# A change to a kernel

A Trainium2 kernel in Tile. Each change is traced through the code before it is run; then its result is given, and at the end why.

## The inputs

From the reference program:

~~~python
D_MODEL = 1024
BATCH = 1
SEQ = 256
DEPTH = 1
N_HEADS_A = 8
N_KV_HEADS_A = 2
HEAD_DIM_A = 64
IDX_HEADS = 8
IDX_DIM = 64
TOPK_MAX = 256
Q_BLOCK = 128
CONV_CH = 512
CONV_WIDTH = 31
N_MEM = 256
MEM_HEADS = 4
MEM_HEAD_DIM = 128
N_BRANCHES = 3
N_GROUPS = 4
EXPERTS_PER_GROUP = 8
N_EXPERTS = N_GROUPS * EXPERTS_PER_GROUP
TOP_K_INNER = 2
D_FF_EXPERT = 256
ROPE_THETA = 10000.0
EPS = 1e-6
SPLIT_SIZES = (
    N_HEADS_A * HEAD_DIM_A,
    N_KV_HEADS_A * HEAD_DIM_A,
    N_KV_HEADS_A * HEAD_DIM_A,
    IDX_HEADS * IDX_DIM,
    IDX_DIM,
    IDX_HEADS,
    2 * CONV_CH,
    MEM_HEADS * MEM_HEAD_DIM,
    N_BRANCHES * D_MODEL,
)
IN_COLS = sum(SPLIT_SIZES)
DEPTH_2 = 2
HEAD_DIM = 64
MIX_WIDTH = D_MODEL
ATT_Q_HEADS = (MIX_WIDTH // 2) // HEAD_DIM
ATT_KV_HEADS = 2
ATT_GROUP = ATT_Q_HEADS // ATT_KV_HEADS
ATT_WIDTH = ATT_Q_HEADS * HEAD_DIM
ATT_KV_WIDTH = ATT_KV_HEADS * HEAD_DIM
WINDOW = 128
BLOCK = 128
RWKV_HEADS = (MIX_WIDTH // 4) // HEAD_DIM
N_MOD = 9
def setup_inputs(seed=0):
    out = dict(first_inputs(seed))
    for name, value in second_inputs(seed + 1).items():
        if name != "x":
            out[name + "_2"] = value
    return out
def setup_inputs(seed=0):
    import zlib
    import numpy as np
    out = dict(_drawn_inputs(seed))
    spreads = {}
    factors = {'b_gate': 8.0,
     'ln_b': 4.933,
     'g_mem': 3.443,
     'g_qm': 8.0,
     'g_km': 3.572,
     'b_re': 8.0,
     'att_q_gain_2': 7.604,
     'att_k_gain_2': 7.569,
     'att_sinks_2': 12.271,
     'rwkv_w_w2_2': 8.0,
     'rwkv_a0_2': 3.63,
     'rwkv_a_w2_2': 4.054,
     'rwkv_k_k_2': 2.67,
     'rwkv_gn_w_2': 3.482,
     'rwkv_gn_b_2': 21.868}
    for name, (base, spread) in spreads.items():
        noise = np.random.default_rng([zlib.crc32(name.encode()), seed]).standard_normal(out[name].shape)
        drawn = base * np.exp(spread * noise) if base else spread * noise
        out[name] = __import__('jax').numpy.asarray(drawn.astype(out[name].dtype))
    for name, factor in factors.items():
        out[name] = (out[name] * factor).astype(out[name].dtype)
    return out
~~~

## The kernel

This version passes the check below. Parts that the changes do not touch are left out, as marked.

~~~python
import math
from contextlib import ExitStack, contextmanager
import numpy as np
import concourse.bacc as bacc
import concourse.bass as bass
import concourse.tile as tile
from concourse import mybir
from concourse.bass_utils import run_bass_kernel_spmd
F32 = mybir.dt.float32
F32R = mybir.dt.float32r
I32 = mybir.dt.int32
AF = mybir.ActivationFunctionType
ALU = mybir.AluOpType
AX = mybir.AxisListType
PSUM = bass.MemoryType.PSUM
P = 128
D = 1024
KT = D // P
S = 256
NT = S // P
DFF = 2816
FT = DFF // P
EPS = 1e-6
GN_EPS = 64e-5
NEG = -1e30
GONE = -3e38
CAP = 32
CHUNK = 2048
BEHIND = 2000
TAPS = 1000
AHEAD = 300
B1P = 4
MXP = 1
NX = 4
LEAD = 2
AM = 1
ADA = 5
LATE = 0
AP = (0, 2)
MEM_SCALE = 128 ** -0.5
def _offsets(spec):
    off, at = {}, 0
    for name, n in spec:
        off[name] = (at, n)
        at += n
    return off, at
PV_SPEC = [("ones", 1), ("g_mix", 8), ("ident", 128), ("g_mem", 8), ("g_ffn", 8), ("b_gate", 24), ("conv_w", 124), ("conv_b", 4),
           ("ln_g", 4), ("ln_b", 4), ("c", 8)]
for _l in range(2):
    PV_SPEC += [(f"b_ada{_l}", 72), (f"g_ffn1{_l}", 8), (f"g_mix{_l}", 8), (f"g_ffn2{_l}", 8),
                (f"conv_w{_l}", 6), (f"mu{_l}", 8), (f"a0{_l}", 2), (f"k_k{_l}", 2), (f"k_a{_l}", 2),
                (f"r_k{_l}", 2), (f"gn_w{_l}", 2), (f"gn_b{_l}", 2)]
PV_OFF, PV_N = _offsets(PV_SPEC)
PV0 = 9
BV_SPEC = [("g_qa", 64), ("g_k3", 192), ("g_qm", 128), ("g_km", 128), ("b_r", 36)]
for _l in range(2):
    BV_SPEC += [(f"sinks{_l}", 8), (f"q_gain{_l}", 64), (f"k_gain{_l}", 64)]
BV_OFF, BV_N = _offsets(BV_SPEC)
CS_SPEC = [("rope", 256), ("bias", 512), ("tri", 256), ("blk", 128),
           ("iota", 32)]
CS_OFF, CS_N = _offsets(CS_SPEC)
def _constants():
    c = np.zeros((P, CS_N), np.float32)
    def put(name, a):
        o, n = CS_OFF[name]
        c[:, o : o + n] = np.asarray(a, np.float32).reshape(P, n)
# ... lines 67 to 81 left out
def _level_masks():
    p = np.arange(P)
    lv = []
    for l in range(7):
        s, t = p[:, None] >> l, p[None, :] >> l
        lv.append(((s >> 1) == (t >> 1)) & (s % 2 == 0) & (t % 2 == 1))
    return np.concatenate(lv, axis=1).astype(np.float32)
class Stream:
    def __init__(self, K, name, parts=1):
        self.parts = parts
        self.K, self.ap, self.at, self.live = K, K.aps[name], 0, None
    def raw(self):
        n = self.ap.shape[-1]
        t = self.K.wraw.tile([P, CHUNK], F32, tag="w", name=f"w{self.K.uid()}")
        for c in range(0, n, n // self.parts):
            self.K.nc.sync.dma_start(t[:, c : c + n // self.parts], self.ap[self.at][:, c : c + n // self.parts])
        self.parts = 1
        self.at += 1
        return t
    def split(self):
        n = self.ap.shape[-1]
        w = self.raw()
        out = []
        half = n // 2
        self.K.fill(1)
        for i in range(2):
            out.append(self.K.split(w[:, i * half : (i + 1) * half], half))
        return out
    def tiles(self):
        while True:
            for hi, lo in self.split():
                for j in range(hi.shape[-1] // P):
                    yield hi[:, j * P : (j + 1) * P], lo[:, j * P : (j + 1) * P]
class Kern:
    def __init__(self, ctx, tc, aps):
        self.ctx, self.tc, self.nc, self.aps = ctx, tc, tc.nc, aps
        self.n = 0
        self.filler = None
        self.px, self.bank = "", "pb"
        self.pool_split, self.nsplit = 0, 0
        self.bufs = {"sq": 2, "nt": 2, "adap": 1, "pa": 3, "pb": 1}
        nc = self.nc
        pool = lambda name, bufs, **k: ctx.enter_context(tc.tile_pool(name=name, bufs=bufs, **k))
        self.const = pool("const", 1)
        self.wraw = pool("wraw", 5)
        self.wsp = pool("wsp", 3)
        self.xp = pool("xp", 1)
        self.hp = pool("hp", 2)
        self.small = pool("small", 3)
        self.pmm = pool("pmm", 3, space=PSUM)
        self.paux = pool("paux", 4, space=PSUM)
        cs = self.const.tile([P, CS_N], F32, name="cs")
        pv = self.const.tile([P, PV_N], F32, name="pv")
        bv = self.const.tile([P, BV_N], F32, name="bv")
        nc.scalar.dma_start(pv[:, :PV0], aps["pv"][:, :PV0])
        self.cs_t, self.pv_t, self.bv_t = cs, pv, bv
        self.ident = self.PV("ident")
        self.ones = self.PV("ones")
        self.mod = [self.const.tile([P, 72], F32, name=f"mod{l}") for l in range(2)]
        self.ada_s = [Stream(self, f"w_ada{l}") for l in range(2)]
        self.mhalf = self.const.tile([P, 8], F32, name="mhalf")
        nc.gpsimd.memset(self.mhalf, -0.5)
    def uid(self):
        self.n += 1
        return self.n
    def C(self, name):
        o, n = CS_OFF[name]
        return self.cs_t[:, o : o + n]
    def PV(self, name):
        o, n = PV_OFF[name]
        return self.pv_t[:, o : o + n]
    def BV(self, name):
        o, n = BV_OFF[name]
        return self.bv_t[:, o : o + n]
    @contextmanager
    def on(self, name, bank):
        old = self.px, self.bank
        self.px, self.bank = name, bank
        yield
        self.px, self.bank = old
    def T(self, pool, shape, tag, dt=F32):
        if tag in ("g1", "g2", "b4", "ca", "cyt", "cy") or pool is self.small:
            tag = self.px + tag
        kw = {"bufs": self.bufs[tag]} if tag in self.bufs else {}
        return pool.tile(shape, dt, tag=tag, name=f"{tag}{self.uid()}", **kw)
    def S(self, n, tag="sm"):
        return self.T(self.small, [P, n], f"{tag}{n}")
    def mm(self):
        return self.T(self.pmm, [P, 512], "mm")
    def aux(self):
        return self.T(self.paux, [P, 512], self.bank)
    def split(self, w, n):
        hi = self.T(self.wsp, [P, CHUNK // 2], "wh", F32R)
        lo = self.T(self.wsp, [P, CHUNK // 2], "wl", F32R)
        self.nc.scalar.activation(hi[:, :n], w, AF.Copy)
        self.nsplit += 1
        eng = self.nc.gpsimd if self.pool_split and self.nsplit % self.pool_split == 0 else self.nc.vector
        eng.tensor_tensor(lo[:, :n], w, hi[:, :n].bitcast(F32), op=ALU.subtract)
        return hi[:, :n], lo[:, :n]
    def mm3(self, out, a, b, start, stop):
        nc = self.nc
        nc.tensor.matmul(out, a[0], b[0], start=start, stop=False)
        nc.tensor.matmul(out, a[0], b[1], start=False, stop=False)
        nc.tensor.matmul(out, a[1], b[0], start=False, stop=stop)
    def X(self):
        hi, lo = self.T(self.xp, [P, KT, S], "xh", F32R), self.T(self.xp, [P, KT, S], "xl", F32R)
        return [hi[:, k, :] for k in range(KT)], [lo[:, k, :] for k in range(KT)], (hi, lo)
    def fm(self, tiles, n, kts, X, consume, lead=False):
        for i in range(0, n, 2):
            if lead and i == 0:
# ... lines 192 to 202 left out
            consume(i, ps)
    def fm_raw(self, tiles, n, kts, X, consume):
        for i in range(0, n, 2):
            ps = [self.T(self.paux, [P, 512], "pa") if i % 4 == 0 else self.mm() for _ in range(2)]
            ps = [p[:, : S + 2] for p in ps]
            ws = [next(tiles) for _ in range(2 * kts)] if i < LEAD else None
            order = [(j, kt) for kt in range(kts) for j in range(2)] if ws else [(j, kt) for j in range(2) for kt in range(kts)]
            for j, kt in order:
                w = ws[j * kts + kt] if ws else next(tiles)
                self.mm3(ps[j], w, (X[0][kt], X[1][kt]), kt == 0, kt == kts - 1)
            consume(i, ps)
    def tm(self, stream, n, X, nchunk=2):
        ps = [self.mm()[:, :n] for _ in range(NT)]
        kt = 0
        for c in range(nchunk):
            for hi, lo in stream.split():
                for j in range(KT // nchunk // 2):
                    for tt in range(NT):
                        s = slice(tt * P, tt * P + P)
                        self.mm3(ps[tt], (X[0][kt][:, s], X[1][kt][:, s]),
                                 (hi[:, j * n : (j + 1) * n], lo[:, j * n : (j + 1) * n]), kt == 0, kt == KT - 1)
                    kt += 1
        return ps
    def rstd(self, ssq, n, scale, eps):
        t = self.S(n)
        r = self.S(n)
        self.nc.vector.tensor_scalar(t, ssq, scale, eps, op0=ALU.mult, op1=ALU.add)
        self.nc.gpsimd.tensor_tensor(r, t, self.mhalf[:, :n], op=ALU.pow)
        return r
    def tok_bc(self, r):
        ps = self.aux()[:, :S]
        for tt in range(NT):
            self.nc.tensor.matmul(ps[:, tt * P : tt * P + P], r[:, tt : tt + 1].to_broadcast([P, P]), self.ident,
                                  start=True, stop=True)
        return ps
    def tok_rstd(self, src, kts, scale, eps):
        ssq = [self.aux()[:, :1], self.mm()[:, :1]]
        with self.tc.high_priority(AHEAD):
            for kt in range(kts):
                sq = self.T(self.xp, [P, S], "sq")
                self.nc.scalar.activation(sq, src[:, kt, :], AF.Square)
                for tt in range(NT):
                    self.nc.tensor.matmul(ssq[tt], sq[:, tt * P : tt * P + P], self.ones,
                                          start=kt == 0, stop=kt == kts - 1)
        t = self.S(NT)
        r = self.S(NT)
        for tt in range(NT):
            self.nc.vector.tensor_scalar(t[:, tt : tt + 1], ssq[tt], scale, eps, op0=ALU.mult, op1=ALU.add)
        self.nc.gpsimd.tensor_tensor(r, t, self.mhalf[:, :NT], op=ALU.pow)
        return r
    def rms_stats(self, src, kts, scale, eps):
        return self.tok_bc(self.tok_rstd(src, kts, scale, eps))
    def scaled(self, sc, out, src, g, sh):
        nc = self.nc
        hi, lo = out
        with self.tc.high_priority(AHEAD):
            if sh is not None:
                s2 = sh.unsqueeze(2).to_broadcast([P, KT, 2])
                nc.scalar.copy(hi[:, :, S:], s2)
                nc.vector.tensor_sub(lo[:, :, S:], s2, hi[:, :, S:].bitcast(F32))
            for kt in range(KT):
                nc.scalar.activation(hi[:, kt, :S], src[:, kt, :], AF.Copy, scale=g[:, kt : kt + 1])
                nc.vector.scalar_tensor_tensor(lo[:, kt, :S], src[:, kt, :], g[:, kt : kt + 1], hi[:, kt, :S].bitcast(F32),
                                               op0=ALU.mult, op1=ALU.subtract)
        rb = self.T(sc, [P, S], "rb")
        nc.scalar.copy(rb, self.rms_stats(src, KT, 1.0 / D, EPS))
        return rb
    def norm(self, src, g, sh, X):
        nc = self.nc
        self.apply(src, g, sh, self.rms_stats(src, KT, 1.0 / D, EPS), X)
    def apply(self, src, g, sh, r, X):
        nc = self.nc
        for kt in range(KT):
            t = self.T(self.xp, [P, S], "nt")
            nc.vector.scalar_tensor_tensor(t, src[:, kt, :], g[:, kt : kt + 1], r, op0=ALU.mult, op1=ALU.mult)
            hi, lo = X[0][kt], X[1][kt]
            if sh is None:
                nc.scalar.activation(hi, t, AF.Copy)
                nc.vector.tensor_sub(lo, t, hi.bitcast(F32))
            else:
                s = sh[:, kt : kt + 1]
                nc.scalar.activation(hi, t, AF.Identity, bias=s, scale=1.0)
                nc.vector.scalar_tensor_tensor(lo, t, s, hi.bitcast(F32), op0=ALU.add, op1=ALU.subtract)
    def hilo(self, ps, hi, lo):
        self.nc.scalar.activation(hi, ps, AF.Copy)
        self.nc.vector.tensor_sub(lo, ps, hi.bitcast(F32))
    def rope_tables(self, pool, gain, heads, tag):
        nc = self.nc
        cg = self.T(pool, [P, NT, heads, 64], tag + "c")
        sg = self.T(pool, [P, NT, heads, 64], tag + "s")
        rope = self.C("rope").rearrange("p (t a b) -> p t a b", t=NT, a=4)
        g = gain.rearrange("p (h a b) -> p h a b", h=heads, a=2)
        for tt in range(NT):
            cv = cg[:, tt].rearrange("p h (a b) -> p h a b", a=2)
# ... lines 297 to 302 left out
        return cg, sg
    def rope(self, pool, src, cos, sin, heads, out):
        nc = self.nc
        t = self.T(pool, [P, heads, 64], "g2" if heads > 4 else "g1")
        nc.vector.tensor_tensor(out, src, cos, op=ALU.mult)
        nc.vector.tensor_tensor(t[:, :, 0:32], src[:, :, 32:64], sin[:, :, 0:32], op=ALU.mult)
        nc.vector.tensor_tensor(t[:, :, 32:64], src[:, :, 0:32], sin[:, :, 32:64], op=ALU.mult)
        nc.vector.tensor_add(out, out, t)
    def head_rms(self, pool, ps, heads, hd, out):
        nc = self.nc
        n = heads * hd
        sq = self.T(pool, [P, n], "g2")
        nc.scalar.activation(sq, ps, AF.Square)
        ssq = self.S(heads)
        nc.vector.reduce_sum(ssq, sq.rearrange("p (h d) -> p h d", h=heads), axis=AX.X)
        r = self.rstd(ssq, heads, 1.0 / hd, EPS)
        nc.vector.tensor_tensor(out, ps.rearrange("p (h d) -> p h d", h=heads),
                                r.unsqueeze(2).to_broadcast([P, heads, hd]), op=ALU.mult)
    def tposes(self, srcs):
        ps = self.aux()
        for i, s in enumerate(srcs):
            self.nc.tensor.transpose(ps[:, i * P : i * P + P], s, self.ident)
        return ps
    def pipe(self, units):
        live = []
        for u in units:
            next(u)
            live.append(u)
            if len(live) > 1:
                next(live.pop(0), None)
        for u in live:
            next(u, None)
    def softmax(self, s, sm, nkt, pT, t):
        nc = self.nc
        rc = self.S(2, "rc")
        nc.vector.reciprocal(rc, sm)
        nc.gpsimd.tensor_tensor(s, s, rc.unsqueeze(2).to_broadcast([P, 2, nkt * P]), op=ALU.mult)
        yield
        tp = self.tposes([s[:, a, kt * P : kt * P + P] for kt in range(nkt) for a in range(2)])
        tp = tp.rearrange("p (k a b) -> p k a b", k=2, a=2)
        for kt in range(nkt):
            nc.scalar.copy(pT[kt][:, :, t, :], tp[:, kt])
    def attention(self, pool, qT, kb, vtok, bias, sink, out_hi, out_lo):
        nc = self.nc
        def unit(tt, t, pT):
# ... lines 348 to 362 left out
            for a in range(2):
                nc.scalar.activation(s[:, a, :], s[:, a, :], AF.Exp, bias=nmx[:, a : a + 1], scale=1.0,
                                     accum_out=sm[:, a : a + 1])
            if sink is not None:
# ... lines 367 to 371 left out
            if t < 3:
                return
            po = self.aux()
            for kv in range(2):
                for kt in range(nkt):
                    nc.tensor.matmul(po[kv * 64 : kv * 64 + 64, :], vtok[:, kt, kv * 64 : kv * 64 + 64],
                                     pT[kt][:, kv].rearrange("p t q -> p (t q)"), start=kt == 0, stop=kt == nkt - 1)
            sl = slice(tt * P, tt * P + P)
            self.hilo(po.rearrange("p (t q) -> p t q", t=4), out_hi[:, :, sl], out_lo[:, :, sl])
        def units():
            for tt in range(NT):
                pT = [self.T(pool, [P, 2, 4, P], "b4") for _ in range(tt + 1)]
                for t in range(4):
                    yield unit(tt, t, pT)
        self.pipe(units())
    def block1(self):
        nc, aps = self.nc, self.aps
        with ExitStack() as es:
            self.bufs.update(dg1=3, dg2=3, db4=3, mg2=2, mb4=4, cg1=2, o8=4)
            sc = es.enter_context(self.tc.tile_pool(name="b1", bufs=1))
            o8 = lambda dt=F32: self.T(sc, [P, 2, 4, S], "o8", dt)
            xT = self.T(self.hp, [P, KT, S], "h")
            for q in range(2):
                nc.sync.dma_start(xT[:, 4 * q : 4 * q + 4, :], aps["xT"][:, 4 * q : 4 * q + 4, :])
            with self.tc.high_priority(-LATE):
                nc.scalar.dma_start(self.pv_t[:, PV0:], aps["pv"][:, PV0:])
                nc.scalar.dma_start(self.cs_t, aps["cs"])
                nc.scalar.dma_start(self.bv_t, aps["bv"])
            raw = [o8(F32R).rearrange("p a k s -> p (a k) s") for _ in range(2)]
            rb = self.scaled(sc, raw, xT, self.PV("g_mix"), None)
            raw = [[t[:, k, :] for k in range(KT)] for t in raw]
            X = self.X()
            self.apply(xT, self.PV("g_mix"), None, rb, X)
            self.ada_start()
            self.pool_split = B1P
            with self.on("c", "pb"):
                u = self.conv_glu(sc, raw, rb)
                mT = self.T(self.wraw, [P, KT, S], "w")
                nc.sync.dma_start(mT, aps["mT"])
                with self.tc.high_priority(-TAPS):
                    y = self.conv_taps(sc, u, self.T(self.hp, [P, KT, S], "h")[:, :4, :])
            with self.on("m", "pb"):
                hi, lo = (o8(F32R).rearrange("p a k s -> p (a k) s") for _ in range(2))
                M = [hi[:, k, :] for k in range(KT)], [lo[:, k, :] for k in range(KT)]
                with self.on("", "pb"):
                    self.norm(mT, self.PV("g_mem"), None, M)
            with self.on("d", "pa"):
                qiT, qaT, kba, kbi, va, wi = self.dsa_in(sc, X)
                oa = o8(F32R)
                bias = self.dsa_index(sc, qiT, kbi, wi)
                self.attention(sc, qaT, kba, va, bias, None, oa[:, 0], oa[:, 1])
            with self.on("m", "pb"):
                kmT, vm = self.memory_kv(sc, M)
                qmT = self.memory_q(sc, X)
            with self.on("c", "adap"):
                ob = o8(F32R)
                self.conv_norm(sc, y, ob)
            with self.on("m", "pb"):
                om = o8(F32R)
                self.memory_attention(sc, kmT, vm, qmT, om)
            self.pool_split = 0
            bg = self.half_vec(self.PV("b_gate"), 24)
            gm = o8().rearrange("p a k s -> p (a k) s")
            acc = self.T(self.hp, [P, KT, S], "h")
            gs, bs = Stream(self, "w_gt").tiles(), Stream(self, "w_br").tiles()
            def gate(b, dst):
                def f(i, ps):
                    for j in range(2):
                        col = b * KT + i + j
                        nc.scalar.activation(dst(i + j), ps[j], AF.Tanh, bias=bg[:, col : col + 1], scale=0.5)
                return f
            def mult(g, ps):
                nc.vector.scalar_tensor_tensor(g, g, 1.0, ps, op0=ALU.add, op1=ALU.mult)
            def branch_b(i, ps):
                for j in range(2):
                    mult(gm[:, i + j, :], ps[j])
            def branch_m(i, ps):
                for j in range(2):
                    mult(acc[:, i + j, :], ps[j])
                    nc.gpsimd.tensor_tensor(acc[:, i + j, :], acc[:, i + j, :], gm[:, i + j, :], op=ALU.add)
# ... lines 452 to 457 left out
                def branch_a(i, ps):
                    for j in range(2):
                        mult(th[j], ps[j])
                        nc.vector.tensor_add(acc[:, p + j, :], acc[:, p + j, :], th[j])
                self.fm(gs, 2, KT, X, lambda i, ps: gate(0, lambda n: th[n % 2])(p, ps))
                self.fm(bs, 2, 4, self.rows(oa), branch_a)
            M = self.X()
            for n in range(KT):
                self.hilo(acc[:, n, :], M[0][n], M[1][n])
            def resid(i, ps):
                for j in range(2):
                    h = xT[:, i + j, :]
                    nc.vector.scalar_tensor_tensor(h, ps[j], 0.5, h, op0=ALU.mult, op1=ALU.add)
            self.fm(Stream(self, "w_o").tiles(), KT, KT, M, resid)
            return xT
    def dsa_in(self, sc, X):
        nc = self.nc
        ka, sa = self.rope_tables(sc, self.BV("g_k3"), 3, "k3")
        qa_c, qa_s = self.rope_tables(sc, self.BV("g_qa"), 1, "qa")
        rope = self.C("rope").rearrange("p (t a b) -> p t a b", t=NT, a=2)
        kba = self.T(sc, [P, 2, S], "kba")
        kbi = self.T(sc, [P, 2, S], "kbi")
        nc.gpsimd.memset(kba, 0.0)
        nc.gpsimd.memset(kbi, 0.0)
        va = self.T(sc, [P, NT, P], "va")
        wi = self.T(sc, [P, NT, 8], "wi")
        ps = self.tm(Stream(self, "w_ka"), 328, X)
        for tt in range(NT):
            sl = slice(tt * P, tt * P + P)
            nc.scalar.copy(va[:, tt, :], ps[tt][:, 192:320])
            nc.vector.tensor_scalar_mul(wi[:, tt, :], ps[tt][:, 320:328], 64 ** -0.5 * 8 ** -0.5)
            kn = self.T(sc, [P, 3, 64], "g1")
            self.head_rms(sc, ps[tt][:, :192], 3, 64, kn)
            kr = self.T(sc, [P, 4, 64], "g1")
            self.rope(sc, kn, ka[:, tt], sa[:, tt], 3, kr[:, 0:3, :])
            nc.vector.tensor_copy(kr[:, 3, :], kr[:, 2, :])
            krf = kr.rearrange("p h d -> p (h d)")
            tp = self.tposes([krf[:, :P], krf[:, P:]])
            for i, kb in enumerate((kba, kbi)):
                nc.scalar.copy(kb[0:64, 0, sl], tp[0:64, i * P : i * P + P])
                nc.scalar.copy(kb[64:128, 1, sl], tp[64:128, i * P : i * P + P])
        def heads_q(stream, norm):
            ps = self.tm(stream, 512, X)
            qT = self.T(sc, [P, 4, S], "b4")
            for tt in range(NT):
                qr = self.T(sc, [P, 8, 64], "g2")
                if norm:
                    qn = self.T(sc, [P, 8, 64], "g2")
                    self.head_rms(sc, ps[tt], 8, 64, qn)
                    c = qa_c[:, tt].to_broadcast([P, 8, 64])
                    s = qa_s[:, tt].to_broadcast([P, 8, 64])
                else:
                    qn = ps[tt].rearrange("p (h d) -> p h d", h=8)
                    c = rope[:, tt, 0:1].to_broadcast([P, 8, 64])
                    s = rope[:, tt, 1:2].to_broadcast([P, 8, 64])
                self.rope(sc, qn, c, s, 8, qr)
                qf = qr.rearrange("p h d -> p (h d)")
                tp = self.tposes([qf[:, t * P : t * P + P] for t in range(4)])
                nc.scalar.copy(qT[:, :, tt * P : tt * P + P], tp.rearrange("p (t q) -> p t q", t=4))
            return qT
        qiT = heads_q(Stream(self, "w_qi"), False)
        qaT = heads_q(Stream(self, "w_qa"), True)
        return qiT, qaT, kba, kbi, va, wi
# ... lines 521 to 547 left out
    def half_vec(self, v, n):
        t = self.T(self.small, [P, n], f"hv{n}")
        self.nc.vector.tensor_scalar_mul(t, v, 0.5)
        return t
    def rows(self, o):
        return [o[:, 0, k, :] for k in range(4)], [o[:, 1, k, :] for k in range(4)]
    def mem_heads(self, sc, ps, tt, out, gain):
        nc = self.nc
        n = self.T(sc, [P, 4, P], "g2")
        self.head_rms(sc, ps, 4, P, n)
        if gain is not None:
            nc.gpsimd.tensor_tensor(n, n, gain.unsqueeze(1).to_broadcast([P, 4, P]), op=ALU.mult)
        tp = self.tposes([n[:, h, :] for h in range(4)])
        nc.scalar.copy(out[:, :, tt * P : tt * P + P], tp.rearrange("p (h q) -> p h q", h=4))
# ... lines 562 to 567 left out
        ps = self.tm(Stream(self, "w_km"), 512, M)
        for tt in range(NT):
            self.mem_heads(sc, ps[tt], tt, kT, gg)
        ps = self.tm(Stream(self, "w_vm"), 512, M)
# ... lines 572 to 574 left out
    def memory_q(self, sc, X):
        ps = self.tm(Stream(self, "w_qm"), 512, X)
        qT = self.T(sc, [P, 4, S], "b4")
        for tt in range(NT):
            self.mem_heads(sc, ps[tt], tt, qT, None)
        return qT
    def memory_attention(self, sc, kT, vt, qT, o):
# ... lines 582 to 605 left out
        def units():
            for h2 in range(2):
                p = self.T(sc, [P, NT, 2, NT, P], "b4")
                for tt in range(NT):
                    yield unit(h2, tt, [p[:, kt] for kt in range(NT)])
        self.pipe(units())
    def conv_glu(self, sc, X, rb):
        nc = self.nc
        pad = 30
        u = self.T(sc, [P, 4, pad + S], "cu")
        nc.gpsimd.memset(u[:, :, :pad], 0.0)
        def glu(i, ps):
            t = self.T(self.xp, [P, S], "nt")
            a = u[:, i // 2, pad:]
            nc.vector.tensor_mul(t, ps[1], rb)
            nc.vector.tensor_mul(a, ps[0], rb)
            nc.scalar.activation(t, t, AF.Tanh, scale=0.5)
            nc.vector.scalar_tensor_tensor(a, t, 1.0, a, op0=ALU.add, op1=ALU.mult)
        self.fm(Stream(self, "w_cv", 2).tiles(), 8, KT, X, glu, lead=True)
        return u
    def conv_taps(self, sc, u, y):
        nc = self.nc
        cw = self.PV("conv_w").rearrange("p (c j) -> p c j", c=4)
        for c in range(4):
            acc = y[:, c, :]
            if c in AP:
                nc.scalar.activation(acc, u[:, c, 0:S], AF.Copy, scale=cw[:, c, 0:1])
                for j in range(1, 31):
                    t = self.T(sc, [P, S], "g1")
                    if j % AM:
                        nc.scalar.activation(t, u[:, c, j : j + S], AF.Copy, scale=cw[:, c, j : j + 1])
                    else:
                        nc.gpsimd.tensor_tensor(t, u[:, c, j : j + S], cw[:, c, j : j + 1].to_broadcast([P, S]), op=ALU.mult)
                    nc.gpsimd.tensor_tensor(acc, acc, t, op=ALU.add)
            else:
                nc.vector.tensor_scalar(acc, u[:, c, 0:S], cw[:, c, 0:1], None, op0=ALU.mult)
                for j in range(1, 31):
                    nc.vector.scalar_tensor_tensor(acc, u[:, c, j : j + S], cw[:, c, j : j + 1], acc,
                                                   op0=ALU.mult, op1=ALU.add)
        return y
    def conv_norm(self, sc, y, o):
        nc = self.nc
        for c in range(4):
            nc.vector.tensor_scalar(y[:, c, :], y[:, c, :], 0.5, self.PV("conv_b")[:, c : c + 1], op0=ALU.mult, op1=ALU.add)
        mean = self.aux()[:, :S]
        for c in range(4):
            nc.tensor.matmul(mean, self.ones.to_broadcast([P, P]), y[:, c, :], start=c == 0, stop=c == 3)
        mb = self.T(sc, [P, S], "g1")
        nc.scalar.activation(mb, mean, AF.Copy, scale=1.0 / 512)
        nc.vector.tensor_sub(y, y, mb.unsqueeze(1).to_broadcast([P, 4, S]))
        r = self.rms_stats(y, 4, 1.0 / 512, EPS)
        hg = self.half_vec(self.PV("ln_g"), 4)
        hb = self.half_vec(self.PV("ln_b"), 4)
        for c in range(4):
            z = self.T(sc, [P, S], "g1")
            t = self.T(sc, [P, S], "g1")
            nc.vector.scalar_tensor_tensor(z, y[:, c, :], hg[:, c : c + 1], r, op0=ALU.mult, op1=ALU.mult)
            nc.scalar.activation(t, z, AF.Tanh, bias=hb[:, c : c + 1], scale=1.0)
            nc.scalar.activation(z, z, AF.Identity, bias=hb[:, c : c + 1], scale=1.0)
            nc.vector.scalar_tensor_tensor(z, t, 1.0, z, op0=ALU.add, op1=ALU.mult)
            self.hilo(z, o[:, 0, c, :], o[:, 1, c, :])
    def moe(self, h):
        with ExitStack() as es:
            self.bufs.update(g1=4, wx=NX)
            sc = es.enter_context(self.tc.tile_pool(name="moe", bufs=1))
            es.enter_context(self.on("", "pa"))
            self.experts(sc, h)
    def experts(self, sc, h):
            nc, aps = self.nc, self.aps
            seq = [0]
            def weights(stream):
                seq[0] += 1
                if seq[0] % (NX + 5) > NX or seq[0] % (NX + 5) == 0:
                    return stream.raw()
                t = self.T(sc, [P, CHUNK], "wx")
                nc.sync.dma_start(t, stream.ap[stream.at])
                stream.at += 1
                return t
# ... lines 684 to 689 left out
            def load():
                return ahead.pop(0) if ahead else weights(next(loads))
# ... lines 692 to 709 left out
            L = self.T(sc, [P, NT, 36], "L")
# ... lines 711 to 719 left out
            def W(name, *shape):
                return self.T(sc, [P, NT, *shape], name)
            def bc(v, n):
                return v.unsqueeze(2).to_broadcast([P, NT, n])
            def first(v, n, tag):
                mx, eq, mn, oh = W(tag + "m", 1)[:, :, 0], W(tag + "e", n), W(tag + "n", 1)[:, :, 0], W(tag + "o", n)
                nc.vector.reduce_max(mx, v, axis=AX.X)
                nc.vector.tensor_tensor(eq, v, bc(mx, n), op=ALU.is_equal)
                nc.vector.scalar_tensor_tensor(eq, eq, -100.0, i32[:, :n].unsqueeze(1).to_broadcast([P, NT, n]),
                                               op0=ALU.mult, op1=ALU.add)
                nc.vector.tensor_reduce(mn, eq, axis=AX.X, op=ALU.min)
                nc.vector.tensor_tensor(oh, eq, bc(mn, n), op=ALU.is_equal)
                return mx, oh
# ... lines 733 to 789 left out
            G = self.T(sc, [P, NT, 32 * CAP], "G", F32R)
            CW = self.T(sc, [P, NT, 32 * CAP], "CW")
            CT = self.T(sc, [P, 8, S], "CT")
# ... lines 793 to 815 left out
            for g in range(8):
# ... lines 817 to 832 left out
                if g == 0:
                    gather(1)
                sg = self.T(sc, [P, S], "g1")
                hid = self.T(sc, [P, S], "g1")
                nc.scalar.activation(sg, ps[:, :S], AF.Silu)
                nc.vector.tensor_mul(hid, sg, ps[:, S:])
                tp = self.tposes([hid[:, :P], hid[:, P:]])
                hT = self.T(sc, [P, 2, P], "g1")
                nc.scalar.copy(hT, tp[:, :S].rearrange("p (k q) -> p k q", k=2))
                py = [self.mm(), self.mm()]
                for kt in range(2):
# ... lines 844 to 848 left out
                y = self.T(sc, [P, D], "y")
                for nb in range(2):
                    nc.scalar.copy(y[:, nb * 512 : nb * 512 + 512], py[nb])
                for q in range(4):
                    ps = self.aux().rearrange("p (a b) -> p a b", a=2)
                    for a in range(2):
                        dm = 2 * q + a
                        nc.tensor.matmul(ps[:, a, :], y[:, dm * P : dm * P + P], CT[:, g, :], start=True, stop=True)
                    hv = h[:, 2 * q : 2 * q + 2, :]
                    nc.vector.tensor_add(hv, hv, ps)
    def moe_dense(self, sc, h, x, acc, scr, M1, M2, w1, w2):
        nc, aps = self.nc, self.aps
        r = self.rms_stats(h, KT, 1.0 / D, EPS)
        g = self.PV("g_ffn")
        for kt in range(KT):
            nc.vector.scalar_tensor_tensor(x[:, kt, :], h[:, kt, :], g[:, kt : kt + 1], r, op0=ALU.mult, op1=ALU.mult)
        wc = self.T(sc, [P, NT, 32], "wc")
        for tt in range(NT):
            nc.vector.tensor_scalar(wc[:, tt, :], M1[:, tt, :], w1[:, tt : tt + 1], None, op0=ALU.mult)
            nc.vector.scalar_tensor_tensor(wc[:, tt, :], M2[:, tt, :], w2[:, tt : tt + 1], wc[:, tt, :],
                                           op0=ALU.mult, op1=ALU.add)
        nc.vector.memset(acc, 0.0)
        for e in range(32):
            g, j = divmod(e, 4)
            c = slice(j * 512, j * 512 + 512)
            for kt in range(KT):
                nc.sync.dma_start(scr[kt][:, :512], aps["w_up"][g * 8 + kt, :, c])
            for q in range(4):
                nc.sync.dma_start(scr[q][:, 512:], aps["w_dn"][g * 4 + q, :, c])
            hid = self.T(sc, [P, 2, S], "dh")
            for i in range(2):
                ps = [self.mm()[:, :S], self.mm()[:, :S]]
                for b in range(2):
                    n = 2 * b + i
                    for kt in range(KT):
                        nc.tensor.matmul(ps[b], scr[kt][:, n * P : n * P + P], x[:, kt, :], start=kt == 0, stop=kt == KT - 1)
                nc.scalar.activation(hid[:, i, :], ps[0], AF.Silu)
                nc.vector.tensor_mul(hid[:, i, :], hid[:, i, :], ps[1])
            for tt in range(NT):
                for nb in range(2):
                    ps = self.mm()
                    for kt in range(2):
                        nc.tensor.matmul(ps, hid[:, kt, tt * P : tt * P + P], scr[2 * kt + nb][:, 512:], start=kt == 0, stop=kt == 1)
                    a = acc[:, tt, nb * 512 : nb * 512 + 512]
                    nc.vector.scalar_tensor_tensor(a, ps, wc[:, tt, e : e + 1], a, op0=ALU.mult, op1=ALU.add)
        for tt in range(NT):
            for q in range(2):
                tp = self.tposes([acc[:, tt, (4 * q + j) * P : (4 * q + j + 1) * P] for j in range(4)])
                hv = h[:, 4 * q : 4 * q + 4, tt * P : tt * P + P]
                nc.vector.tensor_add(hv, hv, tp.rearrange("p (j q) -> p j q", j=4))
    def ada_start(self):
        nc = self.nc
        c = self.PV("c")
        t = self.S(8, "ca")
        nc.scalar.activation(t, c, AF.Tanh, scale=0.5)
        nc.vector.scalar_tensor_tensor(t, t, 1.0, c, op0=ALU.add, op1=ALU.mult)
        nc.vector.tensor_scalar_mul(t, t, 0.5)
        self.cact = self.const.tile([P, KT, 32], F32, name="cact")
        nc.vector.tensor_copy(self.cact, t.unsqueeze(2).to_broadcast([P, KT, 32]))
        self.filler = self.ada_steps(0, range(ADA))
    def fill(self, n):
        for _ in range(n):
            if self.filler is not None and next(self.filler, None) is None:
                self.filler = None
    def ada_steps(self, l, units, pool=None):
        halves = self.ada_halves(l, pool)
        for unit in units:
            yield from self.ada(l, unit, halves)
# ... lines 917 to 930 left out
    def ada(self, l, unit, halves):
# ... lines 932 to 934 left out
        ps = self.T(self.paux, [P, 512], "adap")[:, :n]
        for kt in range(KT):
            for j in range(4):
                if j % per == 0:
                    w = next(halves)
                nc.tensor.matmul(ps[32 * j : 32 * j + 32, :], self.cact[:, kt, :], w[:, j % per * n : (j % per + 1) * n],
                                 start=kt == 0, stop=kt == KT - 1)
            if (per == 2 or kt % 2 == 1) and kt < KT - 1:
                yield True
        sb = w[:, :n]
        nc.scalar.copy(sb, ps)
        nq = n // P
        with self.on("ada", "adap"):
            tp = self.tposes([sb[:, q * P : q * P + P] for q in range(nq)])
        dst = slice(unit * 16, unit * 16 + 4 * nq)
        src = tp[:, : nq * P].rearrange("p (q j r) -> p j q r", q=nq, j=4)[:, :, :, 0]
        nc.vector.tensor_tensor(self.mod[l][:, dst].rearrange("p (j q) -> p j q", j=4), src,
                                self.PV(f"b_ada{l}")[:, dst].rearrange("p (j q) -> p j q", j=4), op=ALU.add)
        yield True
    def M(self, l, i):
        return self.mod[l][:, 8 * i : 8 * i + 8]
    def gain(self, l, g, i):
        t = self.S(8, "gsc")
        self.nc.vector.scalar_tensor_tensor(t, self.M(l, i), 1.0, self.PV(g), op0=ALU.add, op1=ALU.mult)
        return t
    def ffn(self, l, h, f):
        nc = self.nc
        base = 0 if f == 1 else 6
        with ExitStack() as es:
            self.bufs.update(g1=6)
            sc = es.enter_context(self.tc.tile_pool(name=f"ffn{l}{f}", bufs=1))
            where = (self.xp, ("xh", "xl")) if (l, f) == (1, 1) else (sc, ("gxh", "gxl"))
            pool, tags = where
            raw = [self.T(pool, [P, KT, S + 2], t, F32R) for t in tags]
            rb = self.scaled(sc, raw, h, self.gain(l, f"g_ffn{f}{l}", base + 1), self.M(l, base))
            X = [[t[:, k, :] for k in range(KT)] for t in raw]
            gt = self.S(8, "gt")
            nc.vector.tensor_scalar(gt, self.M(l, base + 2), 0.5, 0.5, op0=ALU.mult, op1=ALU.add)
            hh = self.T(sc, [P, FT, S], "hh", F32R)
            hl = self.T(sc, [P, FT, S], "hl", F32R)
            def act(i, ps):
                n = i // 2
                s, u = self.T(sc, [P, S], "g1"), self.T(sc, [P, S], "g1")
                b = self.S(2, "fb")
                for j, t in enumerate((s, u)):
                    nc.vector.tensor_copy(b[:, j : j + 1], ps[j][:, S : S + 1])
                    nc.vector.tensor_mul(t, ps[j][:, :S], rb)
                nc.scalar.activation(s, s, AF.Silu, bias=b[:, 0:1], scale=1.0)
                nc.vector.scalar_tensor_tensor(u, u, b[:, 1:2], s, op0=ALU.add, op1=ALU.mult)
                self.hilo(u, hh[:, n, :], hl[:, n, :])
            self.fm_raw(Stream(self, f"w_f{f}i{l}").tiles(), 2 * FT, KT, X, act)
            def resid(i, ps):
                for j in range(2):
                    v = h[:, i + j, :]
                    nc.vector.scalar_tensor_tensor(v, ps[j], gt[:, i + j : i + j + 1], v, op0=ALU.mult, op1=ALU.add)
            H = [hh[:, k, :] for k in range(FT)], [hl[:, k, :] for k in range(FT)]
            self.fm(Stream(self, f"w_f{f}o{l}").tiles(), KT, FT, H, resid)
    def mixer(self, l, h):
        nc, aps = self.nc, self.aps
        with ExitStack() as es:
            self.bufs.update(g1=4, g2=3, rg1=4, rg2=13, rb4=4, ag2=2, ab4=3, cg1=3, rp=2)
            sc = es.enter_context(self.tc.tile_pool(name=f"mix{l}", bufs=1))
            X = self.X()
            self.norm(h, self.gain(l, f"g_mix{l}", 4), self.M(l, 3), X)
            gt = self.S(8, "gt")
            nc.vector.tensor_scalar_add(gt, self.M(l, 5), 1.0)
            mixw = self.T(self.wraw, [P, CHUNK], "w")[:, :1920]
            nc.sync.dma_start(mixw, aps[f"mixw{l}"])
            with self.on("r", "pa"):
                sh = [self.T(sc, [P, 2, S], "g2") for _ in range(4)]
            mu = self.PV(f"mu{l}")
            def shift(i, ps):
                p = self.T(sc, [P, 2, S + 1], "rp")
                nc.gpsimd.memset(p[:, :, 0:1], 0.0)
                for j in range(2):
                    n = i + j
                    nc.scalar.copy(p[:, j, 1:], ps[j])
                    d = self.T(sc, [P, S], "g1")
                    nc.vector.tensor_sub(d, p[:, j, 0:S], p[:, j, 1:])
                    nc.vector.scalar_tensor_tensor(sh[i // 2][:, j, :], d, mu[:, n : n + 1], p[:, j, 1:],
                                                   op0=ALU.mult, op1=ALU.add)
            self.fm(Stream(self, f"w_mr{l}").tiles(), 8, KT, X, shift, lead=True)
            self.pool_split = MXP
            Y = self.X()
            mark = self.tc.cur_priority
            rope_g = self.T(sc, [P, P], "gqk")
            for a in range(2):
                nc.gpsimd.tensor_tensor(rope_g[:, a * 64 : a * 64 + 64], self.BV(f"q_gain{l}"), self.BV(f"k_gain{l}"), op=ALU.mult)
            with self.on("a", "pb"):
                qT = self.T(sc, [P, 4, S], "b4")
            kb = self.T(sc, [P, 2, S], "kb")
            nc.gpsimd.memset(kb, 0.0)
            vt = self.T(sc, [P, NT, P], "vt")
            ps = self.tm(Stream(self, f"w_mk{l}"), 256, X)
# ... lines 1029 to 1051 left out
            def conv_in(i, ps):
                if i < 4:
                    c = self.T(sc, [P, S], "g1")
                    nc.scalar.copy(c, ps[0])
                    nc.vector.tensor_mul(u[:, i // 2, 2:], c, ps[1])
                else:
                    for j in range(2):
                        b = self.T(sc, [P, S], f"cb{j}")
                        nc.scalar.copy(b, ps[j])
                        cg.append(b)
# ... lines 1062 to 1073 left out
            def resid(i, ps):
                for j in range(2):
                    v = h[:, i + j, :]
                    nc.vector.scalar_tensor_tensor(v, ps[j], gt[:, i + j : i + j + 1], v, op0=ALU.mult, op1=ALU.add)
# ... lines 1078 to 1081 left out
    def rwkv(self, l, sc, sh, mixw, Y):
        nc = self.nc
        V = lambda name: self.PV(f"{name}{l}")
# ... lines 1085 to 1090 left out
        nc.scalar.activation(gd, gd, AF.Tanh, scale=0.5)
# ... lines 1092 to 1097 left out
        nc.scalar.activation(ld, ld, AF.Tanh, scale=0.5)
# ... lines 1099 to 1113 left out
        at = t2()
# ... lines 1115 to 1143 left out
        nc.gpsimd.tensor_tensor(kr, kr, self.mhalf, op=ALU.pow)
# ... lines 1145 to 1171 left out
        AB, AK = [], []
# ... lines 1173 to 1183 left out
        YT = self.rwkv_inverse(sc, AB, lvl)
# ... lines 1185 to 1279 left out
def _tiles(w, order):
    return [w[:, n * P : (n + 1) * P].reshape(-1, P, P) for n in order]
def _pairs(w, order=None):
    t = _tiles(w, range(w.shape[1] // P) if order is None else order)
    return [x for n in t for x in n]
def _chunks(tiles):
    a = np.stack(tiles).reshape(-1, CHUNK // P, P, P)
    return np.ascontiguousarray(a.transpose(0, 2, 1, 3)).reshape(-1, P, CHUNK)
def _tokmajor(w, nchunk=2):
    k, n = w.shape
    a = w.reshape(nchunk, k // P // nchunk, P, n).transpose(0, 2, 1, 3)
    return np.ascontiguousarray(a).reshape(nchunk, P, -1)
def _heads(w):
    return w.reshape(w.shape[0], 2, 4, 64).transpose(0, 2, 1, 3).reshape(w.shape[0], 512)
def _headrows(w):
    return w.reshape(2, 4, 64, w.shape[1]).transpose(1, 0, 2, 3).reshape(512, w.shape[1])
def _feat(v):
    return np.asarray(v).reshape(-1, P).T
# ... lines 1298 to 1302 left out
    def put(a, off, name, v):
        o, n = off[name]
        a[: v.shape[0], o : o + n] = v
    put(pv, PV_OFF, "ident", np.eye(P))
    put(pv, PV_OFF, "ones", np.ones((P, 1)))
    def pvec(name, v):
        put(pv, PV_OFF, name, _feat(v))
    def bvec(name, v):
        put(bv, BV_OFF, name, np.broadcast_to(np.asarray(v).reshape(1, -1), (P, np.asarray(v).size)))
# ... lines 1312 to 1364 left out
        at, rw, cv = np.split(m, [768, 1792], axis=1)
# ... lines 1366 to 1379 left out
def _program(ctx, tc, aps, out):
    K = Kern(ctx, tc, aps)
# ... lines 1382 to 1384 left out
    K.filler = None
    K.moe(h)
    aw = ctx.enter_context(tc.tile_pool(name="aw", bufs=2))
# ... lines 1388 to 1397 left out
def kernel(**inputs):
# ... lines 1399 to 1401 left out
    for name, a in arrays.items():
        aps[name] = nc.dram_tensor(f"in_{name}", a.shape, F32, kind="ExternalInput").ap()
    out = nc.dram_tensor("out", (P, KT, S), F32, kind="ExternalOutput").ap()
# ... lines 1405 to 1411 left out
~~~

## The check

Each version is built for the chip and then run in the instruction-level simulator with its race detector on. The run must end, and the outputs must be finite and agree with the reference within bounds. A version can fail by a data race, a semaphore race, a deadlock, NaN or inf, wrong values, a read of memory that it has not written, or a refusal by the build. The simulator fills memory that was never written with NaN and refuses most reads of bytes that still belong to an earlier tile. Tile gives a tile its slot at its first write; tiles of one tag take their slots in the order in which the code first writes them, while other ready work may be reordered; a deadlock over slots is found when the kernel is built.

## Change 1, to the kernel above

~~~diff
--- before.py
+++ after.py
@@ -34,8 +34,9 @@
 NX = 4
 LEAD = 2
 AM = 1
-ADA = 5
-LATE = 0
+ADA = 3
+FILL0 = 2
+FILL1 = 0
 AP = (0, 2)
 MEM_SCALE = 128 ** -0.5
 def _offsets(spec):
@@ -103,7 +104,9 @@
         w = self.raw()
         out = []
         half = n // 2
-        self.K.fill(1)
+        self.K.nsp += 1
+        if self.K.nsp > FILL0 and (self.K.nsp > FILL1 or self.K.nsp % 2):
+            self.K.fill(1)
         for i in range(2):
             out.append(self.K.split(w[:, i * half : (i + 1) * half], half))
         return out
@@ -118,7 +121,7 @@
         self.n = 0
         self.filler = None
         self.px, self.bank = "", "pb"
-        self.pool_split, self.nsplit = 0, 0
+        self.pool_split, self.nsplit, self.nsp = 0, 0, 0
         self.bufs = {"sq": 2, "nt": 2, "adap": 1, "pa": 3, "pb": 1}
         nc = self.nc
         pool = lambda name, bufs, **k: ctx.enter_context(tc.tile_pool(name=name, bufs=bufs, **k))
@@ -250,8 +253,17 @@
             self.nc.vector.tensor_scalar(t[:, tt : tt + 1], ssq[tt], scale, eps, op0=ALU.mult, op1=ALU.add)
         self.nc.gpsimd.tensor_tensor(r, t, self.mhalf[:, :NT], op=ALU.pow)
         return r
-    def rms_stats(self, src, kts, scale, eps):
-        return self.tok_bc(self.tok_rstd(src, kts, scale, eps))
+    def rms_stats(self, r, src, kts, scale, eps):
+        nc = self.nc
+        ps = self.aux()[:, :S]
+        with self.tc.high_priority(AHEAD):
+            for kt in range(kts):
+                sq = self.T(self.xp, [P, S], "sq")
+                nc.scalar.activation(sq, src[:, kt, :], AF.Square)
+                nc.tensor.matmul(ps, self.ones.to_broadcast([P, P]), sq, start=kt == 0, stop=kt == kts - 1)
+        nc.vector.tensor_scalar(r, ps, scale, eps, op0=ALU.mult, op1=ALU.add)
+        nc.gpsimd.tensor_tensor(r, r, self.mhalf[:, 0:1].to_broadcast([P, S]), op=ALU.pow)
+        return r
     def scaled(self, sc, out, src, g, sh):
         nc = self.nc
         hi, lo = out
@@ -264,12 +276,10 @@
                 nc.scalar.activation(hi[:, kt, :S], src[:, kt, :], AF.Copy, scale=g[:, kt : kt + 1])
                 nc.vector.scalar_tensor_tensor(lo[:, kt, :S], src[:, kt, :], g[:, kt : kt + 1], hi[:, kt, :S].bitcast(F32),
                                                op0=ALU.mult, op1=ALU.subtract)
-        rb = self.T(sc, [P, S], "rb")
-        nc.scalar.copy(rb, self.rms_stats(src, KT, 1.0 / D, EPS))
-        return rb
-    def norm(self, src, g, sh, X):
-        nc = self.nc
-        self.apply(src, g, sh, self.rms_stats(src, KT, 1.0 / D, EPS), X)
+        return self.rms_stats(self.T(sc, [P, S], "rb"), src, KT, 1.0 / D, EPS)
+    def norm(self, sc, tag, src, g, sh, X):
+        nc = self.nc
+        self.apply(src, g, sh, self.rms_stats(self.T(sc, [P, S], tag), src, KT, 1.0 / D, EPS), X)
     def apply(self, src, g, sh, r, X):
         nc = self.nc
         for kt in range(KT):
@@ -393,7 +403,7 @@
             xT = self.T(self.hp, [P, KT, S], "h")
             for q in range(2):
                 nc.sync.dma_start(xT[:, 4 * q : 4 * q + 4, :], aps["xT"][:, 4 * q : 4 * q + 4, :])
-            with self.tc.high_priority(-LATE):
+            with self.tc.high_priority(-20):
                 nc.scalar.dma_start(self.pv_t[:, PV0:], aps["pv"][:, PV0:])
                 nc.scalar.dma_start(self.cs_t, aps["cs"])
                 nc.scalar.dma_start(self.bv_t, aps["bv"])
@@ -414,7 +424,7 @@
                 hi, lo = (o8(F32R).rearrange("p a k s -> p (a k) s") for _ in range(2))
                 M = [hi[:, k, :] for k in range(KT)], [lo[:, k, :] for k in range(KT)]
                 with self.on("", "pb"):
-                    self.norm(mT, self.PV("g_mem"), None, M)
+                    self.norm(sc, "rb", mT, self.PV("g_mem"), None, M)
             with self.on("d", "pa"):
                 qiT, qaT, kba, kbi, va, wi = self.dsa_in(sc, X)
                 oa = o8(F32R)
@@ -653,7 +663,7 @@
         mb = self.T(sc, [P, S], "g1")
         nc.scalar.activation(mb, mean, AF.Copy, scale=1.0 / 512)
         nc.vector.tensor_sub(y, y, mb.unsqueeze(1).to_broadcast([P, 4, S]))
-        r = self.rms_stats(y, 4, 1.0 / 512, EPS)
+        r = self.rms_stats(self.T(sc, [P, S], "g1"), y, 4, 1.0 / 512, EPS)
         hg = self.half_vec(self.PV("ln_g"), 4)
         hb = self.half_vec(self.PV("ln_b"), 4)
         for c in range(4):
@@ -858,7 +868,7 @@
                     nc.vector.tensor_add(hv, hv, ps)
     def moe_dense(self, sc, h, x, acc, scr, M1, M2, w1, w2):
         nc, aps = self.nc, self.aps
-        r = self.rms_stats(h, KT, 1.0 / D, EPS)
+        r = self.rms_stats(scr[0][:, :S], h, KT, 1.0 / D, EPS)
         g = self.PV("g_ffn")
         for kt in range(KT):
             nc.vector.scalar_tensor_tensor(x[:, kt, :], h[:, kt, :], g[:, kt : kt + 1], r, op0=ALU.mult, op1=ALU.mult)
@@ -995,7 +1005,7 @@
             self.bufs.update(g1=4, g2=3, rg1=4, rg2=13, rb4=4, ag2=2, ab4=3, cg1=3, rp=2)
             sc = es.enter_context(self.tc.tile_pool(name=f"mix{l}", bufs=1))
             X = self.X()
-            self.norm(h, self.gain(l, f"g_mix{l}", 4), self.M(l, 3), X)
+            self.norm(sc, "g1", h, self.gain(l, f"g_mix{l}", 4), self.M(l, 3), X)
             gt = self.S(8, "gt")
             nc.vector.tensor_scalar_add(gt, self.M(l, 5), 1.0)
             mixw = self.T(self.wraw, [P, CHUNK], "w")[:, :1920]
~~~

### Trace

1. The hunks in order.
- Constants: `ADA` 5 to 3, `LATE` removed, `FILL0 = 2` and `FILL1 = 0` added.
- `Stream.split`: `fill(1)` becomes conditional on a counter `nsp`.
- `Kern.__init__`: `self.nsp` starts at 0.
- `rms_stats` takes a destination `r`. It uses one aux bank [128, 256] fp32, tag `sq`, the `ones` column and `mhalf`.
- `scaled`: the result is written straight into tag `rb`. `norm` takes `sc` and a tag.
- `block1`: the priority offset becomes -20, and the memory norm uses tag `rb` in pool `b1`.
- `conv_norm`: `r` is a new SBUF tile of tag `g1`, where it used to be a PSUM view.
- `moe_dense`: `r` is `scr[0][:, :S]`.
- `mixer`: the norm uses tag `g1` in the mix pool.

2. Fill counter. Trips: nsp=1, `1 > 2` false, no fill; nsp=2, no fill; nsp=3, `3 > 2` and `3 > 0`, fill; every later split fills. `nsp` is created in `__init__`, and the `Stream` objects made there do not call `split` at construction. `raw()` stands before the fill in both versions, so the stream's own tile order is kept. With `ADA` at 3 the filler runs units 0, 1 and 2. Who runs units 3 onward is in the left-out lines of `_program`, so that part stays unjudged. In the printed code `LATE` has one use, and that line is replaced by -20; `high_priority(-TAPS)` shows a negative offset is accepted.

3. New statistic arithmetic. The stationary operand is `self.ones.to_broadcast([P, P])` and the moving operand is `sq` [128, 256]. Output row m is the sum over p of sq[p, s], the same value on every partition. Over kt = 0..7 with `start=kt == 0` and `stop=kt == kts - 1`, it gives the full sum in 256 fp32, 1 KiB, inside one 2 KiB bank. The old route gave the same value by token columns and a broadcast through `ident`. Does `start` clear a neighbour's bits? The aux tile is padded to a whole bank and only one group is open in it. That closes it.

4. Operands. `nc.vector.tensor_scalar(r, ps, scale, eps, ...)` reads one PSUM input and writes fp32 SBUF. `nc.gpsimd.tensor_tensor(r, r, self.mhalf[:, 0:1].to_broadcast([P, S]), op=ALU.pow)` has only SBUF operands if `r` is SBUF; the Trainium skill, on PSUM, bars GpSimd from that memory. Each `r` comes from `sc` or `scr[0]`, and `sc` is an SBUF pool. `mhalf` is memset to -0.5 in `__init__`. `ones` is column 0 of `pv`, inside `pv[:, :PV0]` with PV0 = 9, loaded first; `g_mix` is columns 1 to 8. Both are written before the first `scaled`.

5. Tag `rb` in `b1`, one slot. The first `rb` is written in `scaled`, read by `apply` and by `glu` (`nc.vector.tensor_mul(t, ps[1], rb)`). The memory norm's `rb` is the second tile. Can it hold up what it waits for? Its first write must follow the last `glu` read. `glu` needs its own weights, `X` and `rb`, all traced before the memory norm. The norm's matmuls may fill the `pb` bank early, but first writes within that tag follow code order, so any conv tile of the tag is already past. No cycle follows from the printed lines.

6. Mixer. `self.norm(sc, "g1", ...)` runs with `px` empty, so the tag is `g1` with 4 slots. `r` is read eight times in `apply`, and `apply` allocates only `nt` from `xp`. No second `g1` is needed while `r` lives, and it is free afterwards. Closed by `t = self.T(self.xp, [P, S], "nt")`.

7. `moe_dense`. `r` occupies `scr[0]` columns 0 to 255. It is read in the loop writing `x`, and `nc.sync.dma_start(scr[kt][:, :512], ...)` overwrites it later. This is a tracked write after read. The allocation of `scr` is left out, so its width beyond 512 is taken only from the printed uses.

8. `conv_norm`. The call stands under `with self.on("c", "adap")`, so `px` is "c". `T` turns `g1` into `cg1`, and `self.bufs.update(dg1=3, ..., cg1=2, o8=4)` gives it two slots. First, the bank: `mean` is `adap`, one slot, last read by `nc.scalar.activation(mb, mean, ...)`. The statistic's `ps` is the next `adap` tile and follows through `y`, which needs `mb`. No cycle arises there.

9. Slots of `cg1` in `conv_norm`, by hand. The tiles that `conv_taps` drew are each read by one add and then free; their chain does not depend on anything in `conv_norm`.
- `mb` takes slot 0. It is last read by `nc.vector.tensor_sub(y, y, mb...)`, then slot 0 is free.
- `r` takes slot 1 at `tensor_scalar(r, ps, ...)`. Its readers are the pow and `scalar_tensor_tensor(z, y[:, c, :], hg[:, c : c + 1], r, ...)` for c = 0, 1, 2, 3.
- c = 0: `z` takes slot 0.
- c = 0: `nc.scalar.activation(t, z, AF.Tanh, ...)` is the first write of `t` and needs a third slot.

10. Can either slot come free before `t(0)` is written? Slot 0 holds `z(0)`. Its last readers are `scalar_tensor_tensor(z, t, 1.0, z, ...)`, which needs `t(0)`, and then `hilo`. Slot 1 holds `r`, which is released only after the z write of c = 3. `z(3)` is a `cg1` tile whose first write comes after those of `t(0)`, `z(1)`, `t(1)`, `z(2)` and `t(2)`, since one tag's first writes keep code order. So `t(0)` waits for `r` or `z(0)`, and both wait for `t(0)`.

11. Did the old code have three live tiles? There `r` was the PSUM view returned by `tok_bc`, in the `adap` bank. `cg1` held only `z` and `t` in the loop, exactly two. Is `bufs` changed between the update and this call? The `block1` lines from the update to the `conv_norm` call are printed and contain no other update of `cg1`. The `cg1=3` of `mixer` is set after `block1` has been traced. The pool default `bufs=1` is overridden to 2 and is never 3.

12. Weighing. The arithmetic, operand placement, fill gate, `rb` reuse and mixer use all close. The `cg1` cycle does not depend on timing: three tiles must be alive together in two slots on every schedule, and reordering of other work cannot free one. Slot allocation happens while the kernel is built, so this is met before any value is computed. The forecast is a deadlock over slots at the first `t` of `conv_norm`.

Verdict before the run: it deadlocks (chance of passing: 3 in 100).

### Result

The version deadlocked.

~~~text
DeadlockException: Deadlock detected!
Tile rhv22807_16947 (needed by I-16948, InstTensorScalarPtr from kernel.py::560) is waiting for a slot of tag 'rhv2' of pool 'small' (bufs=3); all of that tag's slots are held by rhv21818_10612, rhv21819_10614, rhv22806_16945.
Tile pb426_1875 (needed by I-1876, InstMatmult from kernel.py::598) is waiting for a slot of tag 'pb' of pool 'paux' (bufs=1); all of that tag's slots are held by pb425_1868.
Tile mm460_2122 (needed by I-2139, InstMatmult from kernel.py::186) is waiting for a slot of tag 'mm' of pool 'pmm' (bufs=3); all of that tag's slots are held by mm437_1913, mm444_1980, mm452_2054.
Tile wh472_2202 (needed by I-2204, InstActivation from kernel.py::179) is waiting for a slot of tag 'wh' of pool 'wsp' (bufs=3); all of that tag's slots are held by wh463_2131, wh465_2135, wh470_2198.
Tile w497_2460 (needed by I-2461, InstDMACopy from kernel.py::98) is waiting for a slot of tag 'w' of pool 'wraw' (bufs=5); all of that tag's slots are held by w468_2190, w475_2257, w482_2324, w489_2391, w496_2458.
Tile cg1398_1781 (needed by I-1783, InstActivation from kernel.py::673) is waiting for a slot of tag 'cg1' of pool 'b1' (bufs=2); all of that tag's slots are held by cg1389_1760, cg1397_1780.
If the tiles on a line above must be live at the same time, raise bufs= for their tag or give some of them another tag.
  line 1415, in kernel: with tile.TileContext(nc, schedule_with_timeline_sim=True) as tc:
~~~

## Trying a fix

Steps 9 and 10 found this fault: `cg1398_1781`, waiting in `conv_norm`, is `t`, while `cg1389_1760` is `r` and `cg1397_1780` is `z`, filling the two `cg1` slots. The repair tried homes `r` elsewhere; tag `rb` already has an idle slot of the right size.

~~~diff
--- before.py
+++ after.py
@@ -664,5 +664,5 @@
         nc.scalar.activation(mb, mean, AF.Copy, scale=1.0 / 512)
         nc.vector.tensor_sub(y, y, mb.unsqueeze(1).to_broadcast([P, 4, S]))
-        r = self.rms_stats(self.T(sc, [P, S], "g1"), y, 4, 1.0 / 512, EPS)
+        r = self.rms_stats(self.T(sc, [P, S], "rb"), y, 4, 1.0 / 512, EPS)
         hg = self.half_vec(self.PV("ln_g"), 4)
         hb = self.half_vec(self.PV("ln_b"), 4)
~~~

With `r` in `rb`, only `z` and `t` stay live in the two `cg1` slots, as before the change. `T` does not prefix `rb`, so `r` is the third tile of that one slot in `b1`; the memory norm's `apply`, its last reader, needs nothing from `conv_norm`. No space is added. The remaining risk is a fault that the build stop hid, in the new numerics or in the left-out code that runs the ada units from 3 on. Chance of passing: 87 in 100.

The patched version passed the check.

The pass confirms that `r` was the third live tile in two slots and that no further fault was hidden up to the check; the patched version was not run on a chip. The patch cures the fault and keeps every hunk of the change. It adds one wait: the first write of `r` now follows the last read of the memory norm's `rb` in `apply`. Raising `cg1` to 3 would need 1 KiB more per partition, and was not run.

## Why change 1 failed

The rule that decides is the stated Tile rule: a tile gets its slot at its first write, and tiles of one tag are first written in code order. The count of three live tiles against two slots comes from the code. Before the change, `r` was the PSUM view returned by `tok_bc`, so the loop kept only `z` and `t` in `cg1`.

On a chip. The build stops while the instructions are being ordered, so no program exists and nothing reaches a chip.

The trace in hindsight. The forecast was right. Steps 8 to 10 decided it and hold: the prefix gives the tag, and the walk finds both slots taken when `t` is first written. Step 11 correctly names what protected the old code.

Step 2 leaves the units from 3 onward open, step 6 takes `px` as empty though the caller of `mixer` is left out, and step 7 takes the width of `scr` from printed uses. The failing run settles none of these. The patched version keeps those parts unchanged and passed, but no run tested any of them alone, and nothing printed shows whether the check ran `moe_dense`.

To carry over. When a helper's result moves from PSUM into a tagged SBUF tile, resolve the tag with its prefix and count the tiles live together in the consuming loop against that tag's `bufs`, including the result itself for as long as a later line or trip still reads it.
